# A change to a kernel

A Trainium2 kernel in Tile. Each change is traced through the code before it is run; then its result is given, and at the end why.

## The inputs

From the reference program:

~~~python
D_MODEL = 1024
BATCH = 1
SEQ = 128
DEPTH = 1
DEC_BATCH = 1
DEC_SEQ = 512
PAST_LEN = 128
GRID_W = 64
D_HYENA = 1024
N_HEADS = 16
HEAD_DIM = 64
D_ATTN = N_HEADS * HEAD_DIM
WIN_ROWS_MAX = 8
WIN_COLS = 16
FILTER_EMB = 33
FILTER_BANDS = (FILTER_EMB - 1) // 2
FILTER_HIDDEN = 64
DECAY_TARGET = 1e-2
FAST_DECAY_PCT = 0.3
SLOW_DECAY_PCT = 1.5
MIN_DECAY = math.log(DECAY_TARGET) / SLOW_DECAY_PCT
MAX_DECAY = math.log(DECAY_TARGET) / FAST_DECAY_PCT
DECAY_SHIFT = 0.05
LN_EPS = 1e-5
ALPHA = (2.0 * DEPTH) ** 0.25
BETA = (8.0 * DEPTH) ** -0.25
D_IN = 4 * D_HYENA + 4 * D_ATTN + 2 * D_MODEL
NEG_INF = -1e30
kernel_name = "hyena_natten_gated_deepnorm_step"
_drawn_inputs = setup_inputs
def setup_inputs(seed: int = 0) -> dict:
    key = jax.random.key(seed)
    ks = jax.random.split(key, 24)
    def nrm(k, shape, s):
        return jax.random.normal(k, shape, jnp.float32) * s
    return {
        "x_prompt": nrm(ks[0], (BATCH, SEQ, D_MODEL), 1.0),
        "x_sample": nrm(ks[1], (DEC_BATCH, DEC_SEQ, D_MODEL), 1.0),
        "c": nrm(ks[2], (DEC_BATCH, D_MODEL), 1.0),
        "cache_k": nrm(ks[3], (DEC_BATCH, DEPTH, PAST_LEN, N_HEADS, HEAD_DIM), 1.0),
        "cache_v": nrm(ks[4], (DEC_BATCH, DEPTH, PAST_LEN, N_HEADS, HEAD_DIM), 1.0),
        "c_ctx": nrm(ks[5], (D_MODEL,), 1.0),
        "w_ada": nrm(ks[6], (DEPTH, D_MODEL, 3 * D_MODEL), 0.5 * D_MODEL ** -0.5),
        "b_ada": nrm(ks[7], (DEPTH, 3 * D_MODEL), 0.02),
        "w_in": nrm(ks[8], (DEPTH, D_MODEL, D_IN), D_MODEL ** -0.5),
        "conv_w": nrm(ks[9], (DEPTH, 3, 3 * D_HYENA), 0.5),
        "conv_b": nrm(ks[10], (DEPTH, 3 * D_HYENA), 0.02),
        "filt_w1": nrm(ks[11], (DEPTH, FILTER_EMB, FILTER_HIDDEN), FILTER_EMB ** -0.5),
        "filt_b1": nrm(ks[12], (DEPTH, FILTER_HIDDEN), 0.1),
        "filt_w2": nrm(ks[13], (DEPTH, FILTER_HIDDEN, FILTER_HIDDEN), FILTER_HIDDEN ** -0.5),
        "filt_b2": nrm(ks[14], (DEPTH, FILTER_HIDDEN), 0.1),
        "filt_w3": nrm(ks[15], (DEPTH, FILTER_HIDDEN, 2 * D_HYENA), 0.1 * FILTER_HIDDEN ** -0.5),
        "filt_freq": 1.0 + nrm(ks[16], (DEPTH, 2, FILTER_HIDDEN), 0.1),
        "hyena_d": nrm(ks[17], (DEPTH, D_HYENA), 0.5),
        "rpb": nrm(ks[18], (DEPTH, N_HEADS, 2 * WIN_ROWS_MAX - 1, 2 * WIN_COLS - 1), 0.1),
        "w_bh": nrm(ks[19], (DEPTH, D_HYENA, D_MODEL), BETA * D_HYENA ** -0.5),
        "w_ba": nrm(ks[20], (DEPTH, D_ATTN, D_MODEL), BETA * D_ATTN ** -0.5),
        "w_out": nrm(ks[21], (DEPTH, D_MODEL, D_MODEL), BETA * D_MODEL ** -0.5),
        "ln_g": 1.0 + nrm(ks[22], (DEPTH, D_MODEL), 0.01),
        "ln_b": nrm(ks[23], (DEPTH, D_MODEL), 0.01),
    }
def setup_inputs(seed=0):
    import zlib
    import numpy as np
    out = dict(_drawn_inputs(seed))
    spreads = {}
    factors = {'c': 2.863,
     'cache_k': 8.0,
     'cache_v': 8.0,
     'conv_w': 3.017,
     'conv_b': 8.0,
     'filt_w1': 4.364,
     'filt_b1': 8.0,
     'filt_w2': 4.569,
     'filt_b2': 8.0,
     'filt_w3': 4.2,
     'filt_freq': 8.0,
     'hyena_d': 4.01,
     'rpb': 8.0,
     'w_bh': 3.058,
     'w_ba': 4.928,
     'w_out': 2.879,
     'ln_g': 5.65,
     'ln_b': 5.817}
    for name, (base, spread) in spreads.items():
        noise = np.random.default_rng([zlib.crc32(name.encode()), seed]).standard_normal(out[name].shape)
        drawn = base * np.exp(spread * noise) if base else spread * noise
        out[name] = __import__('jax').numpy.asarray(drawn.astype(out[name].dtype))
    for name, factor in factors.items():
        out[name] = (out[name] * factor).astype(out[name].dtype)
    return out
~~~

## The kernel

This version passes the check below. Parts that the changes do not touch are left out, as marked.

~~~python
import math
from contextlib import ExitStack
import numpy as np
import concourse.bass as bass
import concourse.tile as tile
from concourse import mybir
from concourse._compat import with_exitstack
F32 = mybir.dt.float32
F32R = mybir.dt.float32r
AF = mybir.ActivationFunctionType
ALU = mybir.AluOpType
PSUM = bass.MemoryType.PSUM
D = 1024
LP = 128
LS = 512
NK = 8
NT = 640
HALF = 320
PC = 0
# ... lines 20 to 28 left out
T_Q, T_K, T_V, T_GA, T_MH, T_MA, T_BH, T_BA, T_WO = 32, 40, 48, 56, 64, 72, 80, 88, 96
# ... lines 30 to 38 left out
def tile_hyena_natten_step(ctx: ExitStack, tc: tile.TileContext, a, o):
    nc = tc.nc
    P = 128
# ... lines 42 to 49 left out
    def load_to(dst, src):
        ins = nc.sync.dma_start(dst, src)
# ... lines 52 to 57 left out
    def weave(main, side, n_main, n_side, late=0):
        done, taken = 0, 0
        for _ in main:
            done += 1
            while taken * n_main < (done - late) * n_side:
                if next(side, StopIteration) is StopIteration:
                    break
                taken += 1
        for _ in side:
            pass
# ... lines 68 to 74 left out
    const = left.enter_context(tc.tile_pool(name="const", bufs=1))
    wp = left.enter_context(tc.tile_pool(name="wp", bufs=2))
# ... lines 77 to 86 left out
    def split(dst_h, dst_l, src, eng=None):
        hi = nc.scalar.activation(dst_h, src, AF.Copy)
        return hi, (eng or nc.vector).tensor_tensor(dst_l, src, f(dst_h), op=ALU.subtract)
    def row(pool, tag, name, dt=F32, bufs=NK + 1):
# ... lines 91 to 93 left out
    yh_d, ya_d, mh_d, ma_d = (dram.tile([NK, P, NT], F32, tag=t, name=t) for t in ("yh_d", "ya_d", "mh_d", "ma_d"))
    def load_pack(i):
        pack = const.tile([P, sum(n for _, n in PACKS[i])], F32, tag=f"pack{i}", name=f"pack{i}")
# ... lines 97 to 104 left out
    bss = const.tile([P, 2, NK], F32, tag="bss", name="bss")
    hH = hp.tile([P, NK, NT], F32R, tag="hH", name="hH")
    hL = hp.tile([P, NK, NT], F32R, tag="hL", name="hL")
    st = const.tile([P, NK, 32], F32, tag="st", name="st")
    early, raws, banks = {}, {}, {}
    def wraw(i):
        raws[i] = wp.tile([P, 1024], F32, tag="raw", bufs=3, name=f"raw{i}")
        load_to(raws[i][:], a["wall"][i])
    def wtile(i, eng=None, dst=None, width=P):
# ... lines 114 to 118 left out
            wh = wp.tile([P, 1024], F32R, tag="wh", name=f"wh{i}")
            wl = wp.tile([P, 1024], F32R, tag="wl", bufs=3, name=f"wl{i}")
            dst = [wh[:]], [wl[:]]
        raw, n = raws.pop(i), 1024 // len(dst[0])
        if eng == "dma":
            (wh,), (wl,) = dst
            nc.scalar.activation(wl, raw[:], AF.Copy, scale=-1.0)
            nc.gpsimd.dma_start(wl, a["wall"][i], accum_op=ALU.add)
            nc.scalar.activation(wh, raw[:], AF.Copy)
        else:
            for j, (wh, wl) in enumerate(zip(*dst)):
                split(wh, wl, raw[j] if type(raw) is list else raw[:, n * j : n * j + n], eng)
# ... lines 131 to 135 left out
    def bank(i, ps_pair=None):
        return ps_pair or [acc(f"mm{i}_{hf}") for hf in range(2)]
    def accumulate(ps, w, k, xh, xl, lead=(0, 1, 2)):
        passes = (w[0], xh), (w[0], xl), (w[1], xh)
        for i in lead:
            wt, x = passes[i]
            for hf in range(2):
                nc.tensor.matmul(
                    ps[hf][:, :HALF], wt[k], x[:, hf * HALF : (hf + 1) * HALF],
                    start=(i == 0 and k == 0), stop=(i == lead[2] and k == NK - 1), skip_group_check=True,
                )
    def proj(i, xh=None, xl=None, eng=None, dst=None, low_last=False):
        if i in banks:
            return banks.pop(i)
        w = wtile(i, eng, dst)
        ps = bank(i)
        if low_last:
            steps = [(i, k) for k in range(NK) for i in range(2)] + [(2, k) for k in range(NK)]
            for n, (i, k) in enumerate(steps):
                for p, cs in zip(ps, CS):
                    nc.tensor.matmul(
                        p[:, :HALF], w[i // 2][k], (hH, hL)[i % 2][:, k, cs],
                        start=n == 0, stop=n == len(steps) - 1, skip_group_check=True,
                    )
                if n % 3 == 2 and n < len(steps) - 1:
                    yield
            return ps
        for k in range(NK):
            accumulate(ps, w, k, xh[k] if xh else hH[:, k], xl[k] if xl else hL[:, k])
            if k < NK - 1:
                yield
        return ps
# ... lines 168 to 173 left out
    def temp(tag, name, bufs=1):
# ... lines 175 to 180 left out
    def sin_layer(fs, products, dst):
# ... lines 182 to 187 left out
        for i, p in enumerate(ps):
# ... lines 189 to 201 left out
    def hidden_layers():
        z, w1, w2 = out["zemb"], out["fw1"][:33], out["fw2"]
        hf1 = temp("u", "hf1", 4)[:, :320]
        yield from sin_layer(out["fs1"], [(0, 64 * i, w1, z[:, 320 * i : 320 * i + 320]) for i in range(2)], hf1)
        hf2 = blocks[:, 2 * NT : 3 * NT]
        rows_ = [slice(64 * i, 64 * i + 64) for i in range(2)]
        yield from sin_layer(out["fs2"], [(i, 0, w2[rs], hf1[rs]) for i, rs in enumerate(rows_)], hf2)
        nc.scalar.activation(hid[:], hf2, AF.Copy)
# ... lines 210 to 220 left out
    def prologue():
# ... lines 222 to 244 left out
        th0 = const.tile([P, 2 * NK], F32, tag="th0", name="th0")
        spare = const.tile([P, 1], F32, tag="spare", name="spare")
# ... lines 247 to 251 left out
        nc.vector.tensor_copy(bss[:, 0], out["bss"][:, :NK])
        nc.vector.tensor_scalar_add(bss[:, 1], out["bss"][:, NK:], 1.0)
# ... lines 254 to 256 left out
        for k in range(NK):
            xw = wp.tile([P, 1024], F32, tag="raw", bufs=3, name=f"xw{k}")
# ... lines 259 to 268 left out
            nc.scalar.activation(row_[:], psa[:, : 2 * P], AF.Copy)
# ... lines 270 to 277 left out
            else:
                nc.scalar.activation(wh, wf, AF.Copy)
# ... lines 280 to 295 left out
            mod = const.tile([P, 2, 2], F32, tag="mod", bufs=4, name=f"mod{k}")
# ... lines 297 to 308 left out
            if k == 7:
                raw = raws.pop(9)
                nc.scalar.activation(w9[:, 0], raw[:], AF.Copy)
# ... lines 312 to 324 left out
    def dft_high(*parts):
        for i in parts:
            cs = slice(i * 640, i * 640 + 640)
            nc.scalar.activation(flat(dftH)[:, cs], out["dft"][:, cs], AF.Copy)
    def dft_consts():
        raw = out["dft"]
# ... lines 331 to 338 left out
        raw = hwa.tile([P, 1280], F32, tag="dinv", name="dinv")
# ... lines 340 to 345 left out
    def dft_pair(ps, cls, c_src, s_src):
        for i, (sh, sl) in enumerate((c_src, s_src)):
# ... lines 348 to 357 left out
    def filter_spectrum(q):
# ... lines 359 to 370 left out
        for i, op in enumerate((ALU.add, ALU.subtract)):
# ... lines 372 to 403 left out
        nc.scalar.activation(x[:, 0:6:5], two(pa[:]), AF.Copy)
# ... lines 405 to 422 left out
        nc.scalar.activation(t[:], two(pc[:]), AF.Copy)
# ... lines 424 to 435 left out
        def turn(dst, v, i, src):
            nc.vector.scalar_tensor_tensor(x[:, dst], v, sgn[:, i : i + 1], x[:, src], op0=ALU.mult, op1=ALU.add)
# ... lines 438 to 449 left out
        opened_by[1:] = [nc.scalar.activation(x[:, 4:10:5], two(pp[:]), AF.Copy)]
# ... lines 451 to 463 left out
    def gapped_product(y, x):
        nc.vector.tensor_tensor(y[:, :LP], y[:, :LP], x[:, :LP], op=ALU.mult)
        xs, yb = by_row(x[:, GAP:NG]), y[:, SC : SC + LS]
        for b0, n, src in ((0, 1, xs[:, :, 7:8]), (1, 7, xs[:, :, 0:7])):
            ys = from_blocks(yb[:, 64 * b0 : 64 * (b0 + n)], n)
            nc.vector.tensor_tensor(ys, ys, src, op=ALU.mult)
    def conv_tile(i, dst):
        lo, hi = yield from proj(i, eng="dma")
# ... lines 472 to 474 left out
        nc.scalar.activation(zs[:, 1 : 1 + LP], lo[:, :LP], AF.Copy)
        nat = by_row(zs[:, GAP + 1 : NG + 1])
        nc.scalar.activation(nat[:, :, 7:8], from_blocks(lo[:, B7], 1), AF.Copy)
        nc.scalar.activation(nat[:, :, 0:2], from_blocks(lo[:, B01], 2), AF.Copy)
        nc.scalar.activation(nat[:, :, 2:7], from_blocks(hi[:, :HALF], 5), AF.Copy)
# ... lines 480 to 483 left out
    CS = (slice(0, HALF), slice(HALF, NT))
    def gate(th, p):
        nc.vector.scalar_tensor_tensor(th, th, 1.0, p[:, :HALF], op0=ALU.add, op1=ALU.mult)
    def gate_tile(i, dst, eng=None, low_last=False):
        ps = yield from proj(i, eng=eng, low_last=low_last)
        for p, cs in zip(ps, CS):
            nc.scalar.activation(dst[:, cs], p[:, :HALF], AF.Tanh, scale=0.5)
            gate(dst[:, cs], p)
    def quarter_head(q):
        us = []
        out[f"u{q}"] = us
        for i in range(2):
# ... lines 496 to 501 left out
            yield from conv_tile(*tiles[0])
            yield
            yield from conv_tile(*tiles[1])
# ... lines 505 to 508 left out
    def quarter_tail(q):
        yh = out["yh"]
        for i in range(2):
            n = 2 * q + i
            x0 = hwa.tile([P, ROW], F32, tag="cv", bufs=2, name=f"x0_{n}")
            yield from conv_tile(16 + n, x0)
            yield
            yh[n] = row(yhp, "yh", f"yh{n}")
            yield from gate_tile(24 + n, yh[n][:], "dma")
            gapped_product(yh[n], x0)
            opened.add(n)
            yield
    def long_conv(q):
# ... lines 522 to 524 left out
        def src(cls):
# ... lines 526 to 536 left out
        for g in range(2):
            srcs = [src(2 * g), src(2 * g + 1)]
# ... lines 539 to 543 left out
            if g == 0:
                nc.scalar.activation(e[:, 0:2], two(pc[:]), AF.Copy)
                nc.scalar.activation(e[:, 2:4], two(psn[:]), AF.Copy)
# ... lines 547 to 552 left out
        s4 = src(4)
        pp = aux(f"p_X{q}")
        dft_pair((pp[:, 0:256], pp[:, 256:512]), 4, *s4)
        nc.scalar.activation(X[:, 4:10:5], two(pp[:]), AF.Copy)
# ... lines 557 to 572 left out
    def long_conv_back(q):
# ... lines 574 to 588 left out
        for g, rs_ in enumerate(((0, 2), (1, 3), (4,))):
            pb = aux(f"yb{q}_{g}")
            dst = ye[:, 2 * g : 2 * g + 2] if g < 2 else yp
            for i, r in enumerate(rs_):
# ... lines 593 to 601 left out
            nc.scalar.activation(dst, two(pb[:]) if g < 2 else pb[:, :256], AF.Copy)
            yield
    def gated_conv(q):
# ... lines 605 to 611 left out
        for i in range(2):
# ... lines 613 to 617 left out
            for j, r in enumerate((0, 2, 1, 3)):
                nc.tensor.transpose(oy[:, r * P : r * P + P], ye[:, j, i * P : i * P + P], ident)
            yp_ = yh[:, PC : PC + LP]
            nc.vector.tensor_tensor(yp_, yp_, outp[:, i * P : i * P + P], op=ALU.mult)
            ys = yh[:, SC : SC + LS].rearrange("p (b r d c) -> p r b d c", b=8, r=8, d=2)
            yo = oy[:].rearrange("p (c r b d) -> p r b d c", c=4, r=8, b=8)
            nc.vector.tensor_tensor(ys[:, :, 0], ys[:, :, 0], yo[:, :, 7], op=ALU.mult)
            for d in range(2):
                v = ys[:, :, 1:, d]
                nc.vector.tensor_tensor(v, v, yo[:, :, :7, d], op=ALU.mult)
            nc.sync.dma_start(yh_d[n], yh[:])
            yield
    N_CONV, N_BACK, N_GATED = 10, 7, 2
    def braid(x, y):
        gens = [x, y]
        while gens:
            for g in list(gens):
                if next(g, StopIteration) is StopIteration:
                    gens.remove(g)
                else:
                    yield
    def chain(*gens):
        for g in gens:
            yield from g
    SUMS = ("t1", "t3", "t2", "t4")
    tok = {t: [{}, {}] for t in SUMS}
    def part(t, r, i, j):
        return f(t[:, 4 * i + 2 * r : 4 * i + 2 * r + 2, CS[j]])
    def step(dst, r, i, j, op):
        for t in (hH, hL):
            nc.vector.tensor_tensor(dst, dst, part(t, r, i, j), op=op)
    def scratch(early, name):
        t = hw.tile([P, ROW], F32, tag="u", bufs=4, name=name) if early else at.tile([P, 1024], F32, tag="tm", bufs=4, name=name)
        return two(t[:, :NT])
    def keep(name, r, t):
        pools = [(yhp, "yh", NK + 1)] * 8 if r == 0 else [(tp, "tr", 4)] * 4 + [(sp, "tr", 3)] * 3 + [(at, "tr", 1)]
        for i in range(2):
            pool, tag, bufs = pools[2 * SUMS.index(name) + i]
            tok[name][i][r] = row(pool, tag, f"{name}_{r}{i}", F32R, bufs)
        split(two(tok[name][0][r][:]), two(tok[name][1][r][:]), t)
    def again(name, r):
        t = scratch(False, f"again_{name}{r}")
        hi, lo = (f(two(tok[name][i][r][:])) for i in range(2))
        tc.keep_in_program_order(nc.vector.tensor_tensor(t, hi, lo, op=ALU.add))
        return t
    def first_sums(r, out_):
        t2, t1 = (scratch(True, f"ts{r}{i}") for i in range(2))
        tc.keep_in_program_order(nc.vector.tensor_tensor(t1, part(hH, r, 0, 1), part(hL, r, 0, 1), op=ALU.add))
        yield
        nc.vector.tensor_tensor(t2, t1, part(hH, r, 0, 0), op=ALU.subtract)
        nc.vector.tensor_tensor(t2, t2, part(hL, r, 0, 0), op=ALU.subtract)
        yield
        keep("t1", r, t2)
        yield
        nc.vector.tensor_tensor(t1, part(hH, r, 1, 1), t1, op=ALU.subtract)
        nc.vector.tensor_tensor(t1, t1, part(hL, r, 1, 1), op=ALU.add)
        yield
        keep("t3", r, t1)
        out_.append(t2)
        yield
    def second_sum(r, t):
        step(t, r, 1, 1, ALU.subtract)
        yield
        keep("t2", r, t)
        yield
    def third_sum(r, t):
        step(t, r, 1, 0, ALU.add)
# ... lines 685 to 695 stand in the diff
        yield from second_sum(1, t)
        yield from third_sum(1, t)
        yield from third_sum(0, again("t2", 0))
    def alongside(main, side, every, first=0):
        for i, _ in enumerate(main):
            if i >= first and i % every == 0:
                next(side, None)
            yield
        for _ in side:
            pass
    at = sp = tp = None
    with tc.manual_schedule(engines={mybir.EngineType.PE, mybir.EngineType.DVE, mybir.EngineType.Activation}):
        prologue()
        opening = list(last)
        head = quarter_head(0)
        next(head)
        dft_high(0, 1)
    tc.keep_in_program_order(opening[0])
    dft_consts()
    weave(head, filter_spectrum(0), 2 + NK, N_FILTER)
    pinned[0] = False
    for q in range(3):
        weave(chain(quarter_head(q + 1), quarter_tail(q)), chain(gated_conv(q - 1) if q else (), long_conv(q), braid(long_conv_back(q), filter_spectrum(q + 1))),
              8 * NK, N_GATED * min(q, 1) + N_CONV + N_BACK + N_FILTER)
    ident = out["ident"]
    def rows(h):
        return slice(64 * h, 64 * h + 64)
    def blk(b, n):
        return slice(LP + 64 * b, LP + 64 * (b + n))
    PS_ = slice(PC, PC + LP)
    SLOT = dict(q=NT, ql=NT, k=896, kl=896, v=5 * 256)
    def slot(j, tag, name, dt=F32):
        pool = out["slots_l" if j % 2 == 0 else "slots_q" if tag[0] == "q" else "slots_r"]
        return pool.tile([P, SLOT[tag]], dt, tag=tag, name=name)
    def whole(t):
        return t
    def heads_of(t):
        return two(t)[:, :, :P]
    def q_half(j, hf, src):
        if f"q{j}" not in out:
            out[f"q{j}"], out[f"ql{j}"] = [slot(j, t, f"{t}{j}", F32R) for t in ("q", "ql")]
        q, ql = out[f"q{j}"], out[f"ql{j}"]
        parts = (
            ((slice(256, 576), slice(0, HALF)),) if hf else
            ((slice(0, 128), slice(0, 128)), (slice(128, 256), slice(192, 320)), (slice(576, NT), B7))
        )
        def scale(cs):
            return -0.125 if cs.start == 0 else 0.125
        for cs, ss in parts:
# ... lines 745 to 758 stand in the diff
        parts = (
            ((slice(128, 192), whole, src[:, :64]), (slice(320, 832), heads_of, two(src[:, 64:HALF]))) if hf else
            ((slice(704, 768), whole, src[:, B7]), (slice(0, 128), whole, src[:, B01]), (KP, whole, src[:, PS_]))
        )
# ... lines 763 to 773 stand in the diff
            raw = out[f"ck{j}"]
# ... lines 775 to 785 stand in the diff
        if m:
            v = [slot(0, t, f"v{m}{t}")[:, :n] for t, n in (("k", 512), ("kl", 768))]
            v = [v[0], v[1][:, :512], v[1][:, 512:]]
        else:
            out["v0"] = slot(0, "v", "v0")
            v = [out["v0"][:, 512 * i : min(512 * i + 512, 1280)] for i in range(3)]
        def passes(k):
            wh, wl = w[k // 4][0][k % 4], w[k // 4][1][k % 4]
            return ((hH, wh, k == 0, False), (hL, wh, False, False), (hH, wl, False, k == NK - 1))
        for half in range(2):
            ks = range(4 * half, 4 * half + 4)
            for k in ks:
                for x, wk, first, last in passes(k):
                    for t in range(4):
                        nc.tensor.matmul(
                            ps[t // 2][:, t % 2 * 256 : t % 2 * 256 + 256], x[:, k, P * t : P * t + P], wk,
                            start=first and t % 2 == 0, stop=last, skip_group_check=True,
                        )
                yield
            if half:
                for i in range(2):
                    nc.scalar.activation(v[i], ps[i][:], AF.Copy)
            else:
                pe = acc(f"ve{m}")
            for k in ks:
                for x, wk, first, last in passes(k):
                    nc.tensor.matmul(pe[:, :256], x[:, k, P * 4 :], wk, start=first, stop=last, skip_group_check=True)
            yield
        nc.scalar.activation(v[2], pe[:, :256], AF.Copy)
        nc.sync.dma_start(o["new_v"][:, m * 256 : m * 256 + 256], v[0][:, :256])
        for i in range(3 if m else 0):
            nc.sync.dma_start(v_d[m][:, 512 * i : min(512 * i + 512, 1280)], v[i])
        yield
    def values_back(m):
        out[f"v{m}"] = slot(m, "v", f"v{m}")
        load_to(out[f"v{m}"][:], v_d[m])
# ... lines 822 to 833 stand in the diff
    def attention_setup():
        nonlocal at, sp
        while "early_sums" not in out:
            yield
        hy.close()
        sp = ac.enter_context(tc.tile_pool(name="sp", bufs=1, side="right"))
        at = ac.enter_context(tc.tile_pool(name="at", bufs=1, side="right"))
        biases[0] = [bias_tile(h) for h in range(2)]
        for b, c in ((0, 0), (3, 320)):
            for h in range(2):
                edges[b, h] = at.tile([P, 384], F32, tag=f"edge{b}{h}", name=f"edge{b}{h}")
                nc.gpsimd.memset(edges[b, h][:, c : c + 64], 0.0)
        yield
    def bias_tile(hd):
        tm = at.tile([P, 1024], F32, tag="tm", bufs=4, name=f"tm{hd}")
        load_to(tm[:], a["bias"][hd])
        return tm
    def score(dst, j, qs, ks):
        q, ql, k, kl = (out[f"{t}{j}"] for t in ("q", "ql", "k", "kl"))
        for i, (x, y) in enumerate(((q, k), (ql, k), (q, kl))):
            for h in range(2):
                nc.tensor.matmul(dst[h], x[rows(h), qs], y[rows(h), ks], start=i == 0, stop=i == 2, skip_group_check=True)
    def scores(j, b, s):
        lo, hi = KWIN[b]
        score([t[:, : hi - lo] for t in s], j, blk(2 * b, 2), slice(lo, hi))
    LIVE = (slice(64, 384), slice(0, 384), slice(0, 384), slice(0, 320))
    def probs(j, b, s, tm):
        lo, hi = TWIN[b]
        res = []
        for h in range(2):
            p = edges[b, h] if b in (0, 3) else at.tile([P, 384], F32, tag="p", bufs=4, name=f"p{j}_{h}_{b}")
            pv = p[:, LIVE[b]]
            sm = at.tile([P, 3], F32, tag="sm", bufs=8, name=f"sm{j}_{h}_{b}")
            ins = nc.vector.tensor_tensor_reduce(
                pv, s[h][:, : hi - lo], tm[h][:, lo:hi], -1.0, 3.0e38, ALU.add, ALU.min, accum_out=sm[:, 0:1]
            )
# ... lines 870 to 882 left out
    def transposed(j, b, ps):
        res = []
        for h in range(2):
# ... lines 886 to 888 left out
            for i, x in enumerate(parts):
                nc.tensor.transpose(pt[:, i * P : i * P + P], x, ident)
            ptS = at.tile([P, 384 if b % 2 else 512], F32, tag=f"pts{b % 2}", bufs=2, name=f"pts{j}_{h}_{b}")
            nc.scalar.activation(ptS[:, :n], pt[:, :n], AF.Copy)
# ... lines 893 to 900 left out
            cv = at.tile([P, P], F32, tag="cacheV", bufs=2, name=f"cv{j}")
# ... lines 902 to 905 left out
    def block_probs(n, s):
# ... lines 907 to 921 left out
        if b == 1 and j + 1 < NK:
# ... lines 923 to 934 left out
    def block_values(n, o_):
        j, b = divmod(n, 4)
        for i, (t, _) in enumerate(CHUNKS[b]):
# ... lines 938 to 941 left out
    def prompt_values(j, o_):
        for h in range(2):
            pvm(o_[rows(h)], val(j, 0, h), head[j]["t", 2][h][:, 384:], True, True)
        gated(j, o_, PS_)
    def tiled(i):
        ns = [n for n in (2 * i, 2 * i + 1) if n < 4 * NK]
# ... lines 948 to 967 left out
    def attend(j):
        for i in range(2 * j, 2 * j + 2 if j < 7 else 2 * j + 4):
            tiled(i)
            yield
            if 0 < i < 17:
                turned(i)
                yield
    N_ATT = 4
    def operand(name):
        if name in tok:
            return lambda i, k: tok[name][i][k // 2][:, HALF * (k % 2) : HALF * (k % 2) + HALF]
# ... lines 979 to 983 left out
    def prepare(i0, i1, pin):
        for i in (i0, i1):
            if i not in raws:
                wraw(i)
                loads[i] = last[0]
        ra, rb = raws.pop(i0), raws.pop(i1)
        a11, a12, a21, a22 = (r[:, 512 * h : 512 * h + 512] for r in (ra, rb) for h in range(2))
        src = {0: a11, 4: a12, 5: a22}
        wb = {}
        s_cols = 512 if i0 >= T_BH else NT
        def wsum(j, x, y, op, dst=None):
            src[j] = dst if dst is not None else sp.tile([P, s_cols], F32, tag="s", bufs=3 if i0 >= T_BH else 2, name=f"s{j}_{i0}")[:, :512]
            ins = nc.vector.tensor_tensor(src[j], x, y, op=op)
            if pin and j == 2:
                tc.keep_in_program_order(ins)
        def prep(j):
            if j > 6:
                return
            wb[j] = wp.tile([P, 2, 512], F32R, tag=RING[j % 5], bufs=2 if RING[j % 5] == "wh" else 3, name=f"wb{i0}_{j}")
            if i0 > T_BA and j in (4,):
                nc.scalar.activation(wb[j][:, 1], src[j], AF.Copy, scale=-1.0)
                nc.gpsimd.dma_start(wb[j][:, 1], a["wall"][i0 + (j == 5)][:, 512 * (j > 0) : 512 * (j > 0) + 512], accum_op=ALU.add)
                high[i0, j] = nc.scalar.activation(wb[j][:, 0], src[j], AF.Copy)
            else:
                high[i0, j] = split(wb[j][:, 0], wb[j][:, 1], src[j])[0]
        wsum(2, a11, a21, ALU.subtract)
        wsum(1, src[2], a22, ALU.subtract)
        for j in range(3):
            prep(j)
        wsum(3, a21, a22, ALU.add)
        wsum(6, a12, src[1], ALU.add, src[1])
        for j in range(3, 5):
            prep(j)
        ready[i0] = wb, prep
    def pair_tile(i0, i1, use, operand=operand):
        def halfrow(tag, bufs, name):
            return sp.tile([P, HALF if i0 >= T_BH else 384], F32, tag=tag, bufs=bufs, name=f"{name}{i0}")[:, :HALF]
        if i0 not in ready:
            prepare(i0, i1, False)
        wb, prep = ready.pop(i0)
        ps = {}
        for j in range(7):
            if j < 4:
                ps["xyvz"[j]] = acc(f"sp{i0}_{j}")[:, :HALF]
            dst, x = ps["xyvzxvz"[j]], operand(ORDER[j])
            for k in range(4):
                wh, wl = (wb[j][:, i, P * k : P * k + P] for i in range(2))
                for i, (wk, xi) in enumerate(((wh, 0), (wh, 1), (wl, 0))):
                    nc.tensor.matmul(
                        dst, wk, x(xi, k), start=j < 4 and k == 0 and i == 0, stop=k == 3 and i == 2, skip_group_check=True,
                    )
                if k == 1:
                    yield
            if j == 0:
                u = halfrow("u", 1, "u")
                nc.scalar.activation(u, dst, AF.Copy)
            elif j == 1:
                nc.vector.tensor_tensor(u, dst, u, op=ALU.add)
            elif j == 4:
                use(0, 0, dst)
            else:
                if j != 3:
                    c = halfrow("c", 4, f"c{j}_")
                after = nc.vector.tensor_tensor(c, dst, c if j == 3 else u, op=ALU.add)
                if j != 2:
                    use(*{3: (1, 1), 5: (1, 0), 6: (0, 1)}[j], c)
            prep(j + 5)
            if j == 3 and i0 in GATED_AT:
                gate_row(after)
                gate_load()
            if j == (3 if i0 < T_BH else 1) and (i0, i1) in follow:
                prepare(*follow[i0, i1], True)
# ... lines 1056 to 1062 stand in the diff
                for n in (j, j + 1):
                    out[f"sg{n}"] = at.tile([P, NT], F32, tag="sg", bufs=2, name=f"sg{n}")
            sg = out[f"sg{j + i}"][:, CS[hf]]
            nc.scalar.activation(sg, src, AF.Tanh, scale=0.5)
            gate(sg, src)
        yield from pair_tile(T_GA + j, T_GA + j + 1, use)
    def mix(m):
        t0, dst = (T_MH, mh_d) if m < 4 else (T_MA, ma_d)
        n0 = 2 * (m % 4)
        def use(i, hf, src):
            th = sp.tile([P, 384], F32, tag="c", bufs=4, name=f"th{m}")[:, :HALF] if hf == i == 0 else src
            nc.scalar.activation(th, src, AF.Tanh, scale=0.5)
            nc.scalar.dma_start(dst[n0 + i][:, CS[hf]], th)
        yield from pair_tile(t0 + n0, t0 + n0 + 1, use)
    N_PAIR = 14
    def qk_(j):
        return T_Q + j, T_K + j
    def ga_(j):
        return T_GA + j, T_GA + j + 1
    def mix_(m):
        t = (T_MH if m < 4 else T_MA) + 2 * (m % 4)
# ... lines 1084 to 1097 stand in the diff
    def gate_load():
        k = gate_n[0] // 2
        if gate_n[0] % 2 == 0 and k < NK:
            gate_raw[k] = gp.tile([P, D], F32, tag="gr", name=f"gate{k}")[:]
            load_to(gate_raw[k], a["wgate"][k])
    def gate_row(after):
        k, c = divmod(gate_n[0], 2)
        s_ = st[:, k, c : c + 1]
        if k == 0:
            ins = nc.vector.tensor_scalar_mul(gbc[:, c], gate_raw[k], s_)
        else:
            ins = nc.vector.scalar_tensor_tensor(gbc[:, c], gate_raw[k], s_, gbc[:, c], op0=ALU.mult, op1=ALU.add)
        behind(ins, after)
        tc.keep_in_program_order(ins)
        gate_n[0] += 1
    rs = left.enter_context(ExitStack())
    out["slots_r"] = rs.enter_context(tc.tile_pool(name="slots_r", bufs=1))
    def yh_home(i):
        if i < 4:
            return slot(0, ("q", "ql", "k", "kl")[i], f"yhs{i}", F32R)[:, :NT]
        return row(yhp, "yh", f"yhs{i}", F32R)[:] if i < 13 else row(tp, "tr", f"yhs{i}", F32R, 4)[:]
    yhH, yhL, yraw = [], [], {}
    def yh_raw(n):
        if n not in (4, 5):
            if n % 2 == 0:
                out["stage"] = slot(0, "v", f"yhraw{n}")
            yraw[n] = out["stage"][:, NT * (n % 2) : NT * (n % 2) + NT]
        else:
            yraw[n] = slot(1, ("k", "kl")[n % 2], f"yhraw{n}")[:, :NT]
        load_to(yraw[n], yh_d[n])
        if n == 2:
            behind(last[0], loads[mix_(6)[1]])
    def yh_split(n):
        yhH.append(yh_home(2 * n))
        yhL.append(yh_home(2 * n + 1))
        hi, _ = split(yhH[n], yhL[n], yraw[n])
        if n < 2:
            behind(hi, high[T_GA + 6, 6])
        elif n == 2:
            behind(hi, high[mix_(6)[0], 4])
    def last_pair(main):
        for i, _ in enumerate(main):
            if i == 0:
                for n in range(2):
                    yh_raw(n)
                    yh_split(n)
            elif i == 5:
                wraw(T_BH)
                yh_raw(2)
                yh_raw(3)
                wraw(T_BH + 1)
# ... lines 1149 to 1155 stand in the diff
            4: ((queries_keys(5), mix(3), gates_a(4)), 3 * N_PAIR),
            5: ((queries_keys(6), mix(4)), 2 * N_PAIR),
            6: ((queries_keys(7), mix(5), gates_a(6)), 3 * N_PAIR),
            7: ((mix(6), last_pair(mix(7))), 2 * N_PAIR),
        }[j]
    with tc.manual_schedule(engines={mybir.EngineType.PE}):
        values_back(1)
        before = last[0]
        gate_load()
        behind(last[0], before)
        for j in range(8):
# ... lines 1167 to 1173 stand in the diff
        yh_raw(n)
    for n in range(2, NK):
        yh_split(n)
        if n in (3, 4):
            yh_raw(n + 3)
    rs.close()
    mp = tail.enter_context(tc.tile_pool(name="mp", bufs=1, side="right"))
    sp = tail.enter_context(tc.tile_pool(name="sp2", bufs=1, side="right"))
    lp = left.enter_context(tc.tile_pool(name="lp", bufs=1))
    yaHs, yaLs = (hp.tile([P, NK, NT], F32R, tag=t, name=f"ya_{t}") for t in ("hH", "hL"))
    yaH, yaL = ([t[:, n] for n in range(NK)] for t in (yaHs, yaLs))
    wo = {}
    nc.gpsimd.memset(eps[:], LN_EPS)
    ts = {t: [lp.tile([P, 4, HALF], F32R, tag=f"{t}{i}", name=f"ya_{t}{i}") for i in range(2)] for t in ("t4", "t2", "t3", "t1")}
    wo_raw = {}
    OUT_RAW = {1: 0, 2: 2, 3: 4}
    def out_load(k):
        if k in OUT_RAW:
            wo_raw[k] = mp.tile([P, 2 * NT], F32, tag=f"mh{OUT_RAW[k]}", name=f"wo{k}")[:, :D]
        else:
            wo_raw[k] = wp.tile([P, D], F32, tag="raw", bufs=3, name=f"wo{k}")[:]
        load_to(wo_raw[k], a["wall"][T_WO + k])
    def out_weight(k):
        if k not in wo_raw:
            out_load(k)
        if 0 < k < 5:
            wh, wl = (lp.tile([P, 4 * HALF], F32R, tag=f"{('t2', 't3', 't1', 't4')[k - 1]}{i}", name=f"wo{k}_{i}")[:, :D] for i in range(2))
        elif k == 0:
            wh = slot(0, "v", f"woh{k}", F32R)[:, :D]
            wl = gp.tile([P, D], F32R, tag="gr", name=f"wol{k}")[:]
        else:
            if k == 5:
                wh = hp.tile([P, NK * NT], F32R, tag="hH", name="woh5")[:, :D]
                wl = wp.tile([P, D], F32R, tag="raw", bufs=3, name="wol5")[:]
            else:
                wh = wp.tile([P, D], F32R, tag="wh", name=f"woh{k}")[:]
                wl = wp.tile([P, D], F32R, tag="wl", bufs=3, name=f"wol{k}")[:]
        wo[k] = wh, wl
        split(wh, wl, wo_raw[k])
    def turned_sums(k):
# ... lines 1214 to 1219 left out
        ):
            d = prev[t] = sp.tile([P, HALF], F32, tag="c", bufs=4, name=f"y{t}_{k}")[:]
# ... lines 1222 to 1239 left out
    def gate_bias():
        quarter = lp.tile([P, 1], F32R, tag="quarter", name="quarter")
        nc.scalar.activation(quarter[:], eps[:], AF.Copy, scale=0.0, bias=0.25)
        b0 = gp.tile([P, D], F32, tag="gr", name="b0")
        load_to(b0[:], a["rows"][0:1].to_broadcast([P, D]))
        for c in range(2):
            for half in range(2):
# ... lines 1247 to 1251 left out
                for i, g in enumerate((gh, gl)):
                    nc.tensor.matmul(pg[:], quarter[:].to_broadcast([P, P]), g, start=i == 0, stop=i == 1)
                nc.vector.scalar_tensor_tensor(gbc[:, c, cs], b0[:, cs], 0.25, pg[:], op0=ALU.mult, op1=ALU.add)
    firsts = [proj(T_BH + n, yhH, yhL) for n in range(2)]
    with tc.manual_schedule(engines={mybir.EngineType.PE}):
# ... lines 1257 to 1260 left out
        for n in range(NK):
            ps = firsts[n] if n < 2 else now(proj(T_BH + n, yhH, yhL))
# ... lines 1263 to 1268 left out
            if n < NK - 2:
# ... lines 1270 to 1283 left out
        def merged(n, hf, src):
            th = mas[n][:, CS[hf]]
            gate(th, src)
            pending.append((n, hf, th))
        def finish():
            if not pending:
                return
            n, hf, th = pending.pop(0)
            nc.vector.tensor_tensor(th, th, mh(n)[:, CS[hf]], op=ALU.add)
            split(mH[n][:, CS[hf]], mL[n][:, CS[hf]], th)
# ... lines 1294 to 1302 left out
        for p, (i0, i1) in enumerate(pairs):
            if p == 0:
                wraw(T_BA + 2)
                raw_early(T_BA + 3, gp.tile([P, D], F32, tag="gr", name="raw91"))
# ... lines 1307 to 1309 left out
            for i, _ in enumerate(pair_tile(i0, i1, lambda i, hf, src: merged(2 * p + i, hf, src), ya_operand)):
# ... lines 1311 to 1315 left out
                    raw_early(T_BA + 7, gp.tile([P, D], F32, tag="gr", name="raw95"))
# ... lines 1317 to 1327 left out
    def out_tile(t, split_cols):
        c0 = PC if t == 0 else SC + (t - 1) * P
        if split_cols:
            po = [aux(f"out{t}_{i}") for i in range(len(split_cols))]
            parts = [[(po[i][:, : n], c, n)] for i, (c, n) in enumerate(split_cols)]
        else:
            parts = [[(acc(f"out{t}_{hf}")[:], hf * 512, 512) for hf in range(2)]]
# ... lines 1335 to 1346 left out
    def norm_tile(t, ps, last):
# ... lines 1348 to 1351 left out
        for i, (src, c, n) in enumerate(ps):
            h = slice(c, c + n)
            nc.vector.tensor_tensor(r[:, h], g[:, h], src, op=ALU.mult)
# ... lines 1355 to 1361 left out
        for c, n, eng in ((0, 512, nc.sync), (512, 256, nc.sync), (768, 256, nc.scalar)) if last else ((0, D, nc.sync),):
            h = slice(c, c + n)
            nc.vector.scalar_tensor_tensor(r[:, h], r[:, h], mv[:, 2:3], bc[:, 1, h], op0=ALU.mult, op1=ALU.add)
            eng.dma_start(o["y"][t, :, h], r[:, h])
    for i in range(2):
        load_to(bc[:, i], a["rows"][i + 1 : i + 2].to_broadcast([P, D]))
    res = hp.tile([P, NK, NT], F32, tag="hL", name="res")[:].rearrange("p k n -> p (k n)")
# ... lines 1369 to 1374 left out
def _host_constants():
# ... lines 1376 to 1396 left out
    for cls in range(5):
# ... lines 1398 to 1401 left out
        for i, fn in enumerate((np.cos, np.sin)):
# ... lines 1403 to 1469 left out
def _packed(arrays):
    for i, parts in enumerate(PACKS):
# ... lines 1472 to 1478 left out
_OUTS = dict(y=(5, 128, 1024), new_kT=(8, 128, 128), new_v=(128, 1024))
def kernel(**inputs):
    import concourse.bacc as _bacc
    from concourse.bass_utils import run_bass_kernel_spmd as _run
# ... lines 1483 to 1490 left out
    new_k = np.ascontiguousarray(r["new_kT"].reshape(1024, 128).T).reshape(1, 1, 128, 16, 64)
# ... lines 1492 to 1495 left out
~~~

## The check

Each version is built for the chip and then run in the instruction-level simulator with its race detector on. The run must end, and the outputs must be finite and agree with the reference within bounds. A version can fail by a data race, a semaphore race, a deadlock, NaN or inf, wrong values, a read of memory that it has not written, or a refusal by the build. The simulator fills memory that was never written with NaN and refuses most reads of bytes that still belong to an earlier tile. Tile gives a tile its slot at its first write; tiles of one tag take their slots in the order in which the code first writes them, while other ready work may be reordered; a deadlock over slots is found when the kernel is built.

## Change 1, to the kernel above

~~~diff
--- before.py
+++ after.py
@@ -685,11 +685,12 @@
         yield
         keep("t4", r, t)
         yield
-    def early_sums():
+    def row0_sums():
         t = []
         yield from first_sums(0, t)
         yield from second_sum(0, t[0])
-        yield from first_sums(1, t)
+    def row1_sums():
+        yield from first_sums(1, [])
         out["early_sums"] = True
     def late_sums():
         t = again("t1", 1)
@@ -745,14 +746,10 @@
             nc.scalar.activation(q[:, cs], src[:, ss], AF.Copy, scale=scale(cs))
         for cs, ss in parts:
             nc.vector.scalar_tensor_tensor(ql[:, cs], src[:, ss], scale(cs), f(q[:, cs]), op0=ALU.mult, op1=ALU.subtract)
-    def queries(j):
-        for hf, p in enumerate((yield from proj(T_Q + j, eng="dma", low_last=True))):
-            q_half(j, hf, p[:, :HALF])
-        yield
     def cached_keys(j):
         raw = out[f"ck{j}"] = const.tile([P, 196], F32, tag="pack1", name=f"ck{j}")[:, :P]
         load_to(raw, a["ck"][j])
-    def k_half(j, hf, src, psum=True):
+    def k_half(j, hf, src):
         if f"k{j}" not in out:
             out[f"k{j}"], out[f"kl{j}"] = [slot(j, t, f"{t}{j}", F32R) for t in ("k", "kl")]
         k, kl = out[f"k{j}"], out[f"kl{j}"]
@@ -763,11 +760,7 @@
         for cs, shape, x in parts:
             nc.scalar.activation(shape(k[:, cs]), x, AF.Copy)
         if not hf:
-            kp = src[:, PS_]
-            if psum:
-                kp = const.tile([P, P], F32, tag="kp", name=f"kp{j}")[:]
-                nc.scalar.activation(kp, src[:, PS_], AF.Copy)
-            nc.sync.dma_start(o["new_kT"][j], kp)
+            nc.sync.dma_start(o["new_kT"][j], src[:, PS_])
         for cs, shape, x in parts:
             nc.vector.tensor_tensor(shape(kl[:, cs]), x, f(shape(k[:, cs])), op=ALU.subtract)
         if not hf:
@@ -775,11 +768,6 @@
             nc.scalar.activation(heads_of(k[:, 192:704]), raw.unsqueeze(1).to_broadcast([P, 2, P]), AF.Copy)
             for cs in (slice(192, 320), slice(448, 576)):
                 nc.vector.tensor_tensor(kl[:, cs], raw, f(k[:, cs]), op=ALU.subtract)
-    def keys(j):
-        cached_keys(j)
-        for hf, p in enumerate((yield from proj(T_K + j, eng="dma", low_last=True))):
-            k_half(j, hf, p[:, :HALF])
-        yield
     def values(m):
         w = [wtile(T_V + 2 * m + i, "dma", width=256) for i in range(2)]
         ps = [acc(f"v{m}_{i}") for i in range(2)]
@@ -822,12 +810,12 @@
     N_VALUES = 11
     def hand_over():
         nonlocal tp
-        yield from quarter_tail(3)
+        yield from alongside(quarter_tail(3), row0_sums(), 3, 8)
         hwa_stack.close()
         out["slots_l"] = left.enter_context(tc.tile_pool(name="slots_l", bufs=1))
         out["slots_q"] = left.enter_context(tc.tile_pool(name="slots_q", bufs=1))
         tp = left.enter_context(tc.tile_pool(name="tp", bufs=1))
-        yield from alongside(chain(values(1), values(2), values(3), queries(0), keys(0), values(0)), early_sums(), 1)
+        yield from alongside(chain(values(1), values(2), values(3), values(0)), row1_sums(), 1)
     tail = ctx.enter_context(ExitStack())
     ac = ctx.enter_context(ExitStack())
     edges, biases = {}, {}
@@ -1056,7 +1044,7 @@
             yield
     def queries_keys(j):
         cached_keys(j)
-        yield from pair_tile(T_Q + j, T_K + j, lambda i, hf, src: k_half(j, hf, src, False) if i else q_half(j, hf, src))
+        yield from pair_tile(T_Q + j, T_K + j, lambda i, hf, src: k_half(j, hf, src) if i else q_half(j, hf, src))
     def gates_a(j):
         def use(i, hf, src):
             if (i, hf) == (1, 1):
@@ -1084,14 +1072,15 @@
         return t, t + 1
     runs = (
         (
-            qk_(1), ga_(0), qk_(2), mix_(0), qk_(3), mix_(1), ga_(2), qk_(4), mix_(2), qk_(5), mix_(3), ga_(4),
+            qk_(0), qk_(1), ga_(0), qk_(2), mix_(0), qk_(3), mix_(1), ga_(2), qk_(4), mix_(2), qk_(5), mix_(3), ga_(4),
             qk_(6), mix_(4), qk_(7), mix_(5), ga_(6), mix_(6), mix_(7),
         ),
     )
     follow = {x: y for run in runs for x, y in zip(run, run[1:])}
-    GATED_AT = [runs[0][i][0] for i in (0, 1, 2, 3, 5, 6, 7, 8, 10, 11, 12, 13, 15, 16, 17, 18)]
+    GATED_AT = [runs[0][i + 1][0] for i in (0, 1, 2, 3, 5, 6, 7, 8, 10, 11, 12, 13, 15, 16, 17, 18)]
     weave(hand_over(), chain(gated_conv(2), long_conv(3), long_conv_back(3), gated_conv(3), attention_setup(), late_sums()),
-          4 * NK + 3 * N_VALUES + 16, 2 * N_GATED + N_CONV + N_BACK + 7)
+          65, 2 * N_GATED + N_CONV + N_BACK + 7)
+    prepare(*runs[0][0], False)
     gp = left.enter_context(tc.tile_pool(name="gp", bufs=1))
     gbc = gp.tile([P, 2, D], F32, tag="gbc", name="gbc")
     gate_raw, gate_n = {}, [0]
@@ -1149,7 +1138,7 @@
             yield
     def mains(j):
         return {
-            0: ((queries_keys(1), gates_a(0)), 2 * N_PAIR),
+            0: ((queries_keys(0), queries_keys(1), gates_a(0)), 2 * N_PAIR),
             1: ((queries_keys(2), mix(0)), 2 * N_PAIR),
             2: ((queries_keys(3), mix(1), gates_a(2)), 3 * N_PAIR),
             3: ((queries_keys(4), mix(2)), 2 * N_PAIR),
@@ -1167,7 +1156,7 @@
             main, n_main = mains(j)
             if j in (3, 5):
                 values_back(j // 2 + 1)
-            weave(chain(*main), attend(j), n_main, N_ATT if j < 7 else N_ATT + 3, 1 if j in (2, 4, 6) else 0)
+            weave(chain(*main), attend(j), n_main, N_ATT if j < 7 else N_ATT + 3, 18 if j == 0 else int(j in (2, 4, 6)))
     ac.close()
     pinned[0] = True
     for n in range(4, 6):
~~~

### Trace

1. Hunks in order.
 - `early_sums` splits into `row0_sums` (`first_sums(0)`, `second_sum(0)`) and `row1_sums` (`first_sums(1)`, then the `early_sums` flag). Buffers: `hw` tag `u`, `yhp` tag `yh`, `tp` tag `tr`.
 - `queries` and `keys` go, with their two `proj` calls.
 - `k_half` loses `psum`, and the `kp` tile goes. The `new_kT` DMA now always reads `src[:, PS_]`.
 - `hand_over` runs `row0_sums` beside `quarter_tail(3)`, and `row1_sums` beside `values`.
 - `qk_(0)` heads `runs`, `GATED_AT` shifts by one, the weave count becomes 65, and `prepare(*runs[0][0], False)` is called before `gp`.
 - `mains(0)` gains `queries_keys(0)`, and the weave for j = 0 gets `late=18`.

2. Can the `new_kT` DMA read PSUM? The Trainium skill's PSUM page says DMA cannot reach PSUM. The only caller of `k_half` left is the lambda in `queries_keys`, for i = 1. In `pair_tile`, `use(0, 0, dst)` is the one PSUM argument and has i = 0, so it goes to `q_half`. For i = 1 the calls are `use(1, 1, c)` at j = 3 and `use(1, 0, c)` at j = 5, where `c = halfrow("c", 4, ...)` is an SBUF F32 tile. The DMA stands under `if not hf`, so it reads the `c` of j = 5, written one line earlier by `tensor_tensor(c, dst, ...)`. The source is legal and written.

3. `hw` tag `u`, 4 slots, with `row0_sums` now earlier. `quarter_tail(3)` yields per tile 7 (conv proj) + 1 + 7 (gate proj) + 1 = 16, so 32 in all. `alongside(..., 3, 8)` advances the side at i = 9, 12, 15, 18, 21, 24, 27, 30. `row0_sums` has 5 + 2 = 7 yields, so the eighth call ends it.
 The first scratch pair is written at i = 9. Who holds `u` then? Weave pace: taken·65 < done·28 gives side steps at done = 1, 3, 5, so `gated_conv(2)`, with its two yields, is fully emitted by done = 5. Two live tiles plus two scratch tiles make 4. The later pair for row 1 reuses slots whose last readers (`keep("t3", 0, t1)`, `keep("t2", 0, t)`) are already emitted. No first write waits on a later instruction.

4. `yhp` tag `yh`, NK + 1 = 9 slots. At i = 15 `keep("t1", 0)` writes two rows, at i = 21 t3 two more, at i = 27 t2 two more. yh6 appears after i = 7 and yh7 after i = 23. If yh4 and yh5 were still needed, the total at i = 27 would be 2 + 2 + 6 = 10, over 9. Their last readers are the multiplies and `nc.sync.dma_start(yh_d[n], yh[:])` of `gated_conv(2)`, emitted by done = 5, so they drain without needing any new row. Live demand at i = 27 is yh6, yh7 and 6 sum rows: 8 of 9. t4 of row 0 is written in `late_sums`, which the chain puts after `gated_conv(3)` has freed yh6 and yh7. It fits.

5. Is `tp` still `None` when used? `keep` with r = 0 selects only `yhp`. Row 1 selects `tp` for t1 and t3 (indices 0 to 3), and `row1_sums` is driven only after `tp = left.enter_context(...)`. `tok["t2"][..][0]` exists before `again("t2", 0)`.

6. Could `hy.close()` come too early or never? `attention_setup` loops on `"early_sums" not in out`. The flag is set when `row1_sums` ends: its sixth advance, near main step 38. The side reaches `attention_setup` after 2 + 9 + 7 + 2 = 20 steps, near done = 47. Were it reached sooner, the loop would yield and main would go on. The scratch tiles of both rows are therefore emitted before the close.

7. The count 65: 32 + 3·11, as `values` yields 2·(4 + 1) + 1 = 11. The old 81 was 65 + 16 for the removed projections, and `values(0)` ran past the count in both. The figure sets only interleaving, since `for _ in side` drains the rest.

8. Removed weight use: values(3) is now followed by values(0). How `wtile` fetches or prefetches `raws` stands in omitted lines. If tiles 32 and 40 were already prefetched, `prepare` takes them through `if i not in raws`, and the third `raw` slot serves 48 and 49 in turn. What `wtile` does with a missing entry is unseen, so no finding rests on it.

9. `prepare` for (32, 40) before `gp`: it uses `sp`, made in `attention_setup`, which the drained weave has passed, and `wp`, which is open. `wsum` writes s2, s1, s3 into two `s` slots; s2's last readers, `wsum(1)` and `prep(2)`, precede s3. `wb[0..4]` are [P, 2, 512] F32R, 4096 bytes, equal to the [P, 1024] tiles of the tags `wh` and `wl`. `gate_raw` is not touched there. `ready[32]` is set, so `pair_tile` does not prepare again.

10. `follow` now holds (qk0 → qk1), so at j = 3 pair 1 is prepared with `pin` true. `GATED_AT` read old indices 0, 1, 2, ...; `i + 1` in the longer tuple names the same pairs, ending at old 18, now 19. T_Q + 0 is absent, so the 16 gate rows keep their places. Shift and list agree.

11. Are q0, k0 written before attention reads them? `pair_tile` yields at k == 1 and at the end of each j, 14 in all (N_PAIR). The last call, `use(0, 1, c)`, precedes the fourteenth yield. `attend(0)` first runs when (done − 18)·4 > 0, at done = 19. By then both hf calls of each kind are made, so q0, ql0, k0, kl0 are complete. Main has 42 yields; side steps fall at 19, 26, 33, 40, then the drain. The Python names exist, and Tile orders matmul after write.

12. Slot tags for j = 0: values 1 to 3 stage in `slots_l` `k` and `kl`, with readers `dma_start(v_d...)` and `dma_start(o["new_v"]...)` already emitted. k0 and kl0 come after those, and `v0` has its own tag. k2 comes in `mains(1)`, after `attend(0)` has been drained. No cycle shows. `cached_keys(0)` writes `pack1`; its readers are in `k_half(0, 0)`, before `cached_keys(1)` starts.

13. Operands of `pair_tile` for j = 0: all four sums exist, since `late_sums` is drained by the weave. `hH` and `hL` are unchanged until the later `ya_` tiles. The extra sums add fp32 rounding only, as for j = 1 to 7.

14. Weighing: no printed line gives a fault. The riskiest new access is the early `yh` and `u` slot use beside `quarter_tail(3)`, closed for `yh` by `gated_conv(2)` being emitted by done = 5. Next is the `new_kT` source, closed by `c` being SBUF. Unseen weight prefetch remains the main doubt. The forecast is a pass.

Verdict before the run: it passes the check (chance of passing: 82 in 100).

### Result

The version passed the check.

## Why change 1 passed

A near version deadlocked:

~~~text
DeadlockException: Deadlock detected!
Tile gate1_5020 (needed by I-5021, InstDMACopy from kernel.py::51) is waiting for a slot of tag 'gr' of pool 'gp' (bufs=1); all of that tag's slots are held by gate0_4511.
Tile cv2_5609 (needed by I-5610, InstDMACopy from kernel.py::51) is waiting for a slot of tag 'cacheV' of pool 'at' (bufs=2); all of that tag's slots are held by cv0_4719, cv1_5107.
Tile wl48_4361 (needed by I-4362, InstActivation from kernel.py::125) is waiting for a slot of tag 'wl' of pool 'wp' (bufs=3); all of that tag's slots are held by wb32_1_4268, wb32_2_4271, wb32_4_4280.
[cut]
~~~

From that version to this one:

~~~diff
--- before.py
+++ after.py
@@ -656,7 +656,4 @@
             tok[name][i][r] = row(pool, tag, f"{name}_{r}{i}", F32R, bufs)
         split(two(tok[name][0][r][:]), two(tok[name][1][r][:]), t)
-    def first_pair():
-        prepare(*runs[0][0], False)
-        yield
     def again(name, r):
         t = scratch(False, f"again_{name}{r}")
@@ -700,5 +697,4 @@
         yield from second_sum(1, t)
         yield from third_sum(1, t)
-        yield from first_pair()
         yield from third_sum(0, again("t2", 0))
     def alongside(main, side, every, first=0):
@@ -1085,4 +1081,5 @@
     weave(hand_over(), chain(gated_conv(2), long_conv(3), long_conv_back(3), gated_conv(3), attention_setup(), late_sums()),
           65, 2 * N_GATED + N_CONV + N_BACK + 7)
+    prepare(*runs[0][0], False)
     gp = left.enter_context(tc.tile_pool(name="gp", bufs=1))
     gbc = gp.tile([P, 2, D], F32, tag="gbc", name="gbc")
~~~

The riskiest place is `prepare(*runs[0][0], False)`. It writes five `wb32_*` tiles. The message puts `wb32_1`, `wb32_2` and `wb32_4` in `wl` (`bufs=3`), which fills it; `RING` is not printed, but the other two likely fill `wh` (`bufs=2`). Only the matmuls of the pair tile for 32 and 40 release them, and those are written after the weave.

In the near version `first_pair()` made this call inside `late_sums()`, a side generator. The weave budgets 28 side steps over 65 main steps. Main has 32 + 4·11 = 76, so `values(0)` starts past the budget. The ids agree: `wb32_1_4268`, `wb32_2_4271` and `wb32_4_4280` precede `wl48_4361`, the low half of tile 48 = `T_V`, which `values(0)` loads. The message shows those three holding every `wl` slot.

How the cycle closes is likely this: the pair tile's accumulators come after those of `values(0)` in code order, so its matmuls cannot run first to release `wl`. The waits on `gr` and `cacheV` are likely downstream.

The passing version calls `prepare` after the weave, whose `for _ in side` follows an exhausted main. Every `wh` and `wl` tile of `values(0)` is then ahead in tag order, with readers that do not need `wb32_*`. The rule is the stated one, that tiles of one tag are first written in code order, together with the slot counts in the code.

On a chip. No chip run of this version is shown, and a pass in the simulator leaves that open.

The trace in hindsight. Step 9 came nearest: it noted the drained weave, but only to show that `sp` exists, and compared 4096-byte sizes without counting five tiles against 2 + 3 slots. The deciding risk therefore stayed unclosed, and step 14 ranked `yh` and `u` first instead.

Step 3 is false in "The first scratch pair is written at i = 9": only `t1` is first written there; `t2` follows at i = 12. Its four-slot conclusion survives.

Step 4 makes the same slip in "yh7 after i = 23" and in "Live demand at i = 27 is yh6, yh7 and 6 sum rows: 8 of 9". Only the `row(...)` call for yh7 follows i = 23; its first write is the `AF.Tanh` in `gate_tile`, after the seven yields of its `proj`, at i = 31. At i = 27 the demand is yh6 and six sum rows, 7 of 9, and with yh4 and yh5 it would be 9, not 10. Its conclusion that the rows fit survives.

Step 8 rested on left-out lines of `wtile`; its "the third `raw` slot serves 48 and 49" is a guess. The pass settles its prefetch doubt for the build and simulator. Recounts of 65, 76, 14 yields and side steps 19, 26, 33, 40 hold.

To carry over. When a prefetch that fills every slot of a weight ring is added beside interleaved generators, check that all other users of those tags are emitted before it, or do not stand ahead of the matmuls that release it.
